# A change to a kernel

A Trainium2 kernel in Tile. Each change is traced through the code before it is run; then its result is given, and at the end why.

## The inputs

From the reference program:

~~~python
D_MODEL = 1024
BATCH = 1
SEQ = 512
DEPTH = 2
CHUNK = 64
N_A_LAYERS = max(1, DEPTH // 2)
N_B_LAYERS = DEPTH - N_A_LAYERS
A_HEADS = 16
A_HEAD_DIM = D_MODEL // A_HEADS
A_LEFT_CHUNKS = 8
A_BAND = (A_LEFT_CHUNKS + 1) * CHUNK
A_MAX_REL = 2 * CHUNK
B_HEADS = 16
B_NOPE_DIM = 64
B_ROPE_DIM = 32
B_V_DIM = 64
B_Q_LORA = 384
B_KV_LORA = 256
ROPE_THETA = 10000.0
Q_BLOCK = 128
FFN_DIM = 2816
CONV_WIDTH = 3
NORM_EPS = 1e-6
NEG_INF = -1e30
DEPTH_2 = 1
EPS = 1e-6
DA_HEADS = 8
DA_HEAD_DIM = 64
DA_WIDTH = DA_HEADS * 2 * DA_HEAD_DIM
ML_HEADS = 4
ML_WIDTH = D_MODEL
ML_HEAD_DIM = ML_WIDTH // ML_HEADS
CONV_WIDTH_2 = 4
D_FF = 2816
FFN_RES = 0.5
N_MOD = 9
_drawn_inputs = setup_inputs
def setup_inputs(seed=0):
    out = dict(first_inputs(seed))
    for name, value in second_inputs(seed + 1).items():
        if name != "x":
            out[name + "_2"] = value
    return out
def setup_inputs(seed=0):
    import zlib
    import numpy as np
    out = dict(_drawn_inputs(seed))
    spreads = {}
    factors = {'norm1_g': 8.0,
     'norm2_g': 5.805,
     'kv_mod_b': 8.0,
     'kv_norm_g': 8.0,
     'b_kv_lat_norm_g': 8.0,
     'b_q_norm_g': 8.0,
     'f_conv_b': 6.303,
     'final_g': 2.865,
     'lambda_q1_2': 45.939,
     'lambda_k1_2': 64.0,
     'lambda_q2_2': 14.592,
     'g_subln_2': 50.846,
     'conv_b_2': 8.0,
     'ml_skip_2': 95.714,
     'g_mlnorm_2': 79.021,
     'g_ff2_2': 11.09,
     'g_ff1_2': 5.992}
    for name, (base, spread) in spreads.items():
        noise = np.random.default_rng([zlib.crc32(name.encode()), seed]).standard_normal(out[name].shape)
        drawn = base * np.exp(spread * noise) if base else spread * noise
        out[name] = __import__('jax').numpy.asarray(drawn.astype(out[name].dtype))
    for name, factor in factors.items():
        out[name] = (out[name] * factor).astype(out[name].dtype)
    return out
~~~

## The kernel

This version passes the check below. Parts that the changes do not touch are left out, as marked.

~~~python
import math
from contextlib import ExitStack
import numpy as np
import concourse.bass as bass
import concourse.tile as tile
from concourse import mybir
from concourse.masks import make_identity
from concourse._compat import with_exitstack
F32 = mybir.dt.float32
F32R = mybir.dt.float32r
I32 = mybir.dt.int32
AF = mybir.ActivationFunctionType
ALU = mybir.AluOpType
PSUM = bass.MemoryType.PSUM
T = 512
P = 128
D = 1024
KD = 8
FF = 2816
KF = 22
CH = 64
NCH = T // CH
EPS = 1e-6
NEG = -1e30
BIG = 3.0e38
PARTS = [(0, 8), (8, 16), (16, 20)]
TAIL = 2
_COLS = [
    ("mod_b0", 48), ("mod_b1", 48), ("kv_mod_b", 16), ("b_ada", 72),
    ("norm1_g0", 8), ("norm1_g1", 8), ("norm2_g0", 8), ("norm2_g1", 8),
    ("kv_norm_g", 8), ("lat_g", 2), ("q_norm_g", 3), ("final_g", 8),
    ("cw0", 132), ("cb0", 44), ("cw1", 132), ("cb1", 44),
    ("g_ff1", 8), ("g_mix", 8), ("g_ff2", 8), ("g_final", 8),
    ("g_subln", 1), ("conv_w", 32), ("conv_b", 8), ("ml_skip", 8),
    ("g_mlnorm", 8), ("inv_freq", 1), ("b_if", 1), ("dcm", 8),
]
_OFF = {}
# ... lines 38 to 41 left out
NPAR = _n
def _blocks(w):
    k, n = w.shape
    return np.ascontiguousarray(
        w.reshape(k // P, P, n // P, P).transpose(2, 1, 0, 3).reshape(n // P, P, k)
    )
def _group(b, g):
    n, p, k = b.shape
    return np.ascontiguousarray(b.reshape(n // g, g, p, k).transpose(0, 2, 1, 3).reshape(n // g, p, g * k))
def _slab(w, cols, kts):
    k, n = w.shape
    a = w.reshape(k // P // kts, kts, P, n // cols, cols).transpose(3, 0, 2, 1, 4)
    return np.ascontiguousarray(a.reshape(n // cols, k // P // kts, P, kts * cols))
def _tail(w):
    return _group(_blocks(w[-TAIL * P:]), 4)
def _rows(w, k0, k1, g):
    return _group(_blocks(w[k0 * P:k1 * P]), g)
def _down(o, name, w):
    o[name + "0"] = _rows(w, 0, 8, 1)
    o[name + "1"] = _rows(w, 8, 16, 1)
    o[name + "2"] = _rows(w, 16, 20, 2)
    o[name + "t"] = _tail(w)
def _consts():
# ... lines 65 to 78 left out
    scanm = np.ascontiguousarray(np.stack([
        np.tile(np.where(first, 0.0, 1.0), (4, 1)), np.tile(np.where(first, NEG, 0.0), (4, 1)),
# ... lines 81 to 98 left out
def layout(i):
# ... lines 100 to 130 left out
    o["wkr"] = _blocks(np.tile(i["b_wkr"], (1, 4)))
# ... lines 132 to 154 left out
    o["wpb"] = _blocks(i["w_proj_b_2"][0])
    o["wout"], o["woutt"] = _rows(i["w_out_2"][0], 0, 6, 1), _tail(i["w_out_2"][0])
    o["lam"] = np.ascontiguousarray(np.concatenate(
        [i[f"lambda_{n}_2"] for n in ("q1", "k1", "q2", "k2")], 0))
    return o
FULL = slice(0, T)
HALVES = (slice(0, T // 2), slice(T // 2, T))
class _Norm:
    def __init__(self, k, gs, sh):
        self.k, self.gs, self.sh = k, gs, sh
        self.accs = [k.tmp(tag="acc", bufs=3) for _ in range(2)]
        self.r, self.t = k.norm_tmps()
        self.u = [k.hl(k.gp, "u", 16) for _ in range(KD)]
    def stat(self, j, cs, fast=False):
        k = self.k
        if fast:
            ins = k.sq(self.accs[1], j, k.h[j], cs, first=j == 0)
        else:
            ins = k.sq(self.accs[j // 4], j, k.h[j], cs, eng=None if j // 4 else k.nc.gpsimd, first=j % 4 == 0)
        if j == 0 and cs.start == 0:
            k.lnexp(ins)
    def sums(self, cs):
        return self.k.colsum([(a, self.k.ones) for a in self.accs], cs)
    def apply(self, cs):
        k = self.k
        k.rsqrt(self.r, self.sums(cs), D, cs, self.t)
        self.write(cs)
    def write(self, cs):
        for j in range(KD):
            self.k.norm_mod(self.k.h[j], self.r, self.gs[:, j:j + 1], self.sh[:, j:j + 1], *self.u[j], cs)
class _Norm2(_Norm):
    def __init__(self, k, g, gs, sh):
        super().__init__(k, gs, sh)
        self.g = g
        self.gg = k.gp.tile([P, 8], F32, tag="gs", bufs=3, name="gg")
        k.nc.vector.tensor_tensor(self.gg, g, gs, ALU.mult)
        self.accs2 = [self.accs.pop(), k.tmp(tag="acc", bufs=3)]
        self.r1 = k.tmp(tag="rr", bufs=2)
    def stat(self, j, cs):
        k = self.k
        ins = k.sq(self.accs[0], j, k.h[j], cs, first=j == 0)
        if j == 0 and cs.start == 0:
            k.lnexp(ins)
        k.sq(self.accs2[j // 4], j, k.h[j], cs, self.g[:, j:j + 1], eng=None if j // 4 else k.nc.gpsimd,
             first=j % 4 == 0)
    def apply(self, cs):
        k, nc = self.k, self.k.nc
        ps = k.colsum([(a, k.epsones) for a in self.accs] + [(a, k.ones) for a in self.accs2], cs)
        k.rsqrt(self.r, ps, D, cs, self.t, eps=(k.eps2, EPS * EPS))
        for j in range(KD):
            k.norm_mod(k.h[j], self.r, self.gg[:, j:j + 1], self.sh[:, j:j + 1], *self.u[j], cs)
    def finish(self):
        k, nc = self.k, self.k.nc
        for cs in HALVES:
            k.rsqrt(self.r1, self.sums(cs), D, cs, self.t)
        for j in range(KD):
            h = k.h[j]
            nc.vector.scalar_tensor_tensor(h, h, self.g[:, j:j + 1], self.r1, ALU.mult, ALU.mult)
class _NormOut(_Norm):
    def __init__(self, k, g):
        self.k, self.g = k, g
        self.accs = [k.tmp(tag="acc", bufs=3) for _ in range(2)]
        self.r, self.t = k.norm_tmps()
    def write(self, cs):
        k, nc = self.k, self.k.nc
        for j in range(KD):
            h = k.h[j][:, cs]
            nc.vector.scalar_tensor_tensor(h, h, self.g[:, j:j + 1], self.r[:, cs], ALU.mult, ALU.mult)
            nc.sync.dma_start(k.out[j][:, cs], h)
class _K:
    def __init__(self, ctx, tc, a, out, dbg=None):
        self.tc, self.nc, self.a, self.out = tc, tc.nc, a, out
        self.dbg = dbg
        pool = lambda name, **k: ctx.enter_context(tc.tile_pool(name=name, bufs=1, **k))
        self.gp = pool("gp")
        self.ps = pool("ps", space=PSUM)
        self.dp = pool("dp", space=bass.MemoryType.DRAM)
        self.bg = []
    def col(self, name, j=0, n=1):
        return self.par[:, _OFF[name] + j: _OFF[name] + j + n]
    def tmp(self, shape=(P, T), dt=F32, tag="tmp", bufs=6):
        return self.gp.tile(list(shape), dt, tag=tag, bufs=bufs, name=tag)
    def pg(self, n=T, tag="g"):
        return self.ps.tile([P, n], F32, tag=tag, bufs={"g": 3, "s": 2, "t": 2, "o": 1}[tag], name="ps_" + tag)
    def wload(self, ap, n=1024):
        nc = self.nc
        r = self.gp.tile([P, 1024], F32, tag="wr", bufs=4, name="wr")
        nc.sync.dma_start(r[:, :n], ap)
        h = self.gp.tile([P, 1024], F32R, tag="wh", bufs=3, name="wh")
        l = self.gp.tile([P, 1024], F32R, tag="wl", bufs=3, name="wl")
        nc.scalar.copy(h[:, :n], r[:, :n])
        nc.vector.tensor_tensor(l[:, :n], r[:, :n], h[:, :n].bitcast(F32), ALU.subtract)
        return h, l
    def mm3(self, ps, wh, wl, xh, xl, start, stop):
        mm = self.nc.tensor.matmul
        mm(ps, wh, xh, start=start, stop=False)
        mm(ps, wh, xl, start=False, stop=False)
        mm(ps, wl, xh, start=False, stop=stop)
    def gemm(self, w, acts, off=0, tag="g"):
        ps = self.pg(tag=tag)
        n = len(acts)
        for k, (xh, xl) in enumerate(acts):
            s = slice(off + k * P, off + k * P + P)
            self.mm3(ps, w[0][:, s], w[1][:, s], xh, xl, k == 0, k == n - 1)
        return ps
    def split(self, src, h, l):
        self.nc.scalar.copy(h, src)
        self.nc.vector.tensor_tensor(l, src, h.bitcast(F32), ALU.subtract)
    def hl(self, pool, tag, bufs, src=None):
        h = pool.tile([P, T], F32R, tag=tag, bufs=bufs, name=tag + "h")
        l = pool.tile([P, T], F32R, tag=tag, bufs=bufs, name=tag + "l")
        if src is not None:
            self.split(src, h, l)
        return h, l
    def run_bg(self, n):
        for _ in range(min(n, len(self.bg))):
            self.bg.pop(0)()
    def sq(self, acc, j, src, cs=FULL, scale=1.0, eng=None, first=False):
        nc = self.nc
        if first:
            return nc.scalar.activation(acc[:, cs], src[:, cs], AF.Square, scale=scale)
        s = self.tmp(tag="sq", bufs=2)
        ins = nc.scalar.activation(s[:, cs], src[:, cs], AF.Square, scale=scale)
        (eng or nc.vector).tensor_tensor(acc[:, cs], acc[:, cs], s[:, cs], ALU.add)
        return ins
    def colsum(self, accs, cs=FULL, tag="s"):
        ps = self.pg(tag=tag)[:, :cs.stop - cs.start]
        for n, (acc, w) in enumerate(accs):
            self.nc.tensor.matmul(ps, w, acc[:, cs], start=n == 0, stop=n == len(accs) - 1)
        return ps
    def lnexp(self, ins):
        with self.tc.issue_after(ins.ins):
            self.preload = self.nc.scalar.preload_act_table_set("natural_log_exp_and_others")
    def rsqrt(self, r, ms, dim, cs, tmp, eps=None):
        nc = self.nc
        r, t = r[:, cs], tmp[:, cs]
        with self.tc.issue_after(self.preload.ins):
            nc.scalar.activation(r, ms, AF.Ln, bias=eps[0] if eps else self.eps, scale=1.0 / dim)
            nc.scalar.activation(r, r, AF.Exp, scale=-0.5)
        nc.vector.scalar_tensor_tensor(t, r, -0.5 / dim, r, ALU.mult, ALU.mult)
        nc.vector.scalar_tensor_tensor(t, ms, (eps[1] if eps else EPS) * dim, t, ALU.add, ALU.mult)
        nc.vector.scalar_tensor_tensor(r, t, 1.5, r, ALU.add, ALU.mult)
    def norm_tmps(self):
        return self.tmp(tag="rr", bufs=2), self.tmp(tag="nt", bufs=1)
    def norm_mod(self, src, r, gs, sh, h, l, cs=FULL):
        nc = self.nc
        t = self.tmp(tag="tn", bufs=2)[:, cs]
        nc.vector.scalar_tensor_tensor(t, src[:, cs], gs, r[:, cs], ALU.mult, ALU.mult)
        if sh is None:
            self.split(t, h[:, cs], l[:, cs])
        else:
            nc.scalar.activation(h[:, cs], t, AF.Identity, bias=sh)
            nc.vector.scalar_tensor_tensor(l[:, cs], t, sh, h[:, cs].bitcast(F32), ALU.add, ALU.subtract)
    def latent_norm(self, src, dim, g):
        acc = self.tmp(tag="acc", bufs=3)
        for j, t in enumerate(src):
            ins = self.sq(acc, j, t, first=j == 0)
            if j == 0:
                self.lnexp(ins)
        r, t = self.norm_tmps()
        self.rsqrt(r, self.colsum([(acc, self.ones)]), dim, FULL, t)
        out = []
        for j, t in enumerate(src):
            x = self.hl(self.gp, "u", 16)
            self.norm_mod(t, r, self.col(g, j), None, *x)
            out.append(x)
        return out
    def tail(self, wname, acts, gate, norm):
        ws = [self.wload(self.a[wname][q]) for q in range(2)]
        for cs in HALVES:
            for j in range(8):
                ps = self.pg(tag="gsgtgstg"[j])[:, :T // 2]
                w, off = ws[j // 4], (j % 4) * TAIL * P
                for k in range(TAIL):
                    s = slice(off + k * P, off + k * P + P)
                    self.mm3(ps, w[0][:, s], w[1][:, s], acts[k][0][:, cs], acts[k][1][:, cs], k == 0, k == TAIL - 1)
                self.resid(j, ps, gate[:, j:j + 1], cs)
                norm.stat(j, cs)
            norm.apply(cs)
    def resid(self, j, ps, g, cs=FULL):
        self.nc.vector.scalar_tensor_tensor(self.h[j][:, cs], ps, g, self.h[j][:, cs], ALU.mult, ALU.add)
    def gemm_halves(self, ws, acts):
        pss = [self.pg() for _ in ws]
        for cs in HALVES:
            for w, ps in zip(ws, pss):
                for k, (xh, xl) in enumerate(acts):
                    s = slice(k * P, k * P + P)
                    self.mm3(ps[:, cs], w[0][:, s], w[1][:, s], xh[:, cs], xl[:, cs], k == 0, k == len(acts) - 1)
        return pss
    def gemv(self, j, cact, bias):
        nc = self.nc
        w = self.gp.tile([P, D], F32, tag="wr", bufs=4, name="wr")
        nc.sync.dma_start(w, self.a["mod"][j])
        nc.vector.tensor_tensor_reduce(w, w, cact, 1.0, 0.0, ALU.mult, ALU.add, accum_out=self.mods[:, j:j + 1])
        nc.vector.tensor_tensor(self.mods[:, j:j + 1], self.mods[:, j:j + 1], bias, ALU.add)
    def gain_scale(self, sc, g):
        nc = self.nc
        o = self.gp.tile([P, 8], F32, tag="gs", bufs=3, name="gs")
        nc.vector.scalar_tensor_tensor(o, sc, 1.0, g, ALU.add, ALU.mult)
        return o
    def softmax(self, pool, s, n, add, scale, pn):
        nc = self.nc
        st = self.gp.tile([P, 4], F32, tag="st", bufs=12, name="st")
        p = pool.tile([P, T], F32, tag="p", bufs=pn, name="p")
        nc.vector.tensor_tensor_reduce(p[:, :n], s[:, :n], add, -scale, BIG, ALU.add, ALU.min, accum_out=st[:, 0:1])
        nc.scalar.activation(p[:, :n], p[:, :n], AF.Exp, bias=st[:, 0:1], scale=-1.0, accum_out=st[:, 1:2])
        nc.vector.reciprocal(st[:, 2:3], st[:, 1:2])
        return p, st
    def head(self, pool, probs, v, m):
        nc = self.nc
        pth = pool.tile([P, 13, P], F32R, tag="pth", bufs=2, name="pth")
        ptl = pool.tile([P, 13, P], F32R, tag="ptl", bufs=2, name="ptl")
# ... lines 367 to 373 left out
        ps = self.pg(tag="o")
# ... lines 375 to 379 left out
    def vsplit(self, pool, src):
        h = pool.tile([P, 4, P], F32R, tag="vs", bufs=4, name="vsh")
        l = pool.tile([P, 4, P], F32R, tag="vs", bufs=4, name="vsl")
        self.split(src, h, l)
        return h, l
    def pair_out(self, pool, dram, p, ps, e):
        if e == 0:
            self.o32 = pool.tile([P, T], F32, tag="o", bufs=2, name="o")
        self.nc.scalar.copy(self.o32[64 * e:64 * e + 64], ps[0:64, :])
        if e == 1 and p < 7:
            self.nc.sync.dma_start(dram[p], self.o32)
    def pairs_back(self, dram):
        oo = []
        for p in range(8):
            if p < 7:
                t = self.tmp(tag="tn", bufs=2)
                self.nc.sync.dma_start(t, dram[p])
            else:
                t = self.o32
            oo.append(self.hl(self.gp, "u", 16, t))
        return oo
    def build(self):
        nc, a, gp = self.nc, self.a, self.gp
        self.ones = gp.tile([P, P], F32, tag="ones", name="ones")
        nc.gpsimd.memset(self.ones, 1.0)
        self.onesr = gp.tile([P, P], F32R, tag="onesr", name="onesr")
        nc.vector.tensor_copy(self.onesr, self.ones)
        self.ident = gp.tile([P, P], F32, tag="ident", name="ident")
        make_identity(nc, self.ident)
        self.eps = gp.tile([P, 1], F32, tag="eps", name="eps")
        nc.gpsimd.memset(self.eps, EPS)
        self.eps2 = gp.tile([P, 1], F32, tag="eps2", name="eps2")
        nc.gpsimd.memset(self.eps2, EPS * EPS)
        self.epsones = gp.tile([P, P], F32, tag="epsones", name="epsones")
        nc.gpsimd.memset(self.epsones, EPS)
        self.par = gp.tile([P, NPAR], F32, tag="par", name="par")
        self.mods = gp.tile([P, 184], F32, tag="mods", name="mods")
        self.mask = gp.tile([P, T], F32, tag="mask", name="mask")
        nc.gpsimd.memset(self.mask, 0.0)
        nc.gpsimd.memset(self.mask[0:64, 448:512], NEG)
        self.h = [gp.tile([P, T], F32, tag=f"h{k}", name=f"h{k}") for k in range(KD)]
        with self.tc.tile_pool(name="ca", bufs=1) as ca:
            cact = ca.tile([P, D], F32, tag="cact", name="cact0")
            for k in range(KD):
                nc.sync.dma_start(self.h[k], a["x"][k])
            nc.sync.dma_start(cact, a["c"][0:1, :].to_broadcast([P, D]))
            nc.sync.dma_start(self.par, a["par"])
            nc.scalar.activation(cact, cact, AF.Silu)
            m0, m1 = (lambda j: self.mods[:, 8 * j:8 * j + 8]), (lambda j: self.mods[:, 48 + 8 * j:56 + 8 * j])
            mk, ada = (lambda j: self.mods[:, 96 + 8 * j:104 + 8 * j]), (lambda j: self.mods[:, 112 + 8 * j:120 + 8 * j])
            norm = self.block_a(cact, m0)
            jobs = [(j, 0, "mod_b0") for j in range(40, 48)] + [(j, 96, "kv_mod_b") for j in range(96, 112)] + \
                   [(j, 48, "mod_b1") for j in range(48, 96)]
            self.bg = self.gemv_jobs(cact, jobs)
            with self.tc.tile_pool(name="pr", bufs=1) as pr:
                self.rope_tables(pr)
                norm = self.conv_ffn(0, norm, m0(5), 4, lambda: self.norm_of("kv_norm_g", mk(1), mk(0)))
                cact = ca.tile([P, D], F32, tag="cact", name="cact1")
                nc.sync.dma_start(cact, a["c"][1:2, :].to_broadcast([P, D]))
                nc.scalar.activation(cact, cact, AF.Silu)
                norm = self.mla(norm, m1)
            self.bg = self.gemv_jobs(cact, [(j, 112, "b_ada") for j in range(112, 184)])
            norm = self.conv_ffn(1, norm, m1(5), 4, lambda: _Norm2(
                self, self.col("final_g", 0, 8), self.gain_scale(ada(1), self.col("g_ff1", 0, 8)), ada(0)))
        norm = self.swiglu("1", norm, ada(2), lambda: self.norm_of("g_mix", ada(4), ada(3)))
        norm = self.mix(norm, ada)
        self.swiglu("2", norm, ada(8), lambda: _NormOut(self, self.col("g_final", 0, 8)))
    def gemv_jobs(self, cact, jobs):
        return [lambda j=j, j0=j0, b=b: self.gemv(j, cact, self.col(b, j - j0)) for j, j0, b in jobs]
    def norm_of(self, g, sc, sh):
        return _Norm(self, self.gain_scale(sc, self.col(g, 0, 8)), sh)
    def dump(self, name, tiles):
        if self.dbg and name in self.dbg:
            for k, t in enumerate(tiles):
                self.nc.sync.dma_start(self.dbg[name][k], t)
    def block_a(self, cact, m0):
        nc, a, gp = self.nc, self.a, self.gp
        gs = gp.tile([P, 8], F32, tag="gs", bufs=3, name="gs")
        norm = _Norm(self, gs, m0(0))
        for k in range(KD):
            norm.stat(k, FULL, fast=True)
        self.rsqrt(norm.r, self.colsum([(norm.accs[1], self.ones)]), D, FULL, norm.t)
        u = norm.u
        with self.tc.tile_pool(name="pa", bufs=1) as pa:
            v32 = pa.tile([P, 4, 1024], F32, tag="v32", name="v32")
            banks = [self.pg(tag=c) for c in "gggsstto"]
            vps = [banks[2 * t:2 * t + 2] for t in range(4)]
            for k in range(KD):
                for j in (8 + k, k):
                    self.gemv(j, cact, self.col("mod_b0", j))
                nc.vector.scalar_tensor_tensor(gs[:, k:k + 1], self.mods[:, 8 + k:9 + k], 1.0,
                                               self.col("norm1_g0", k), ALU.add, ALU.mult)
                h, l = u[k]
                self.norm_mod(self.h[k], norm.r, gs[:, k:k + 1], self.mods[:, k:k + 1], h, l)
                w = self.wload(a["wv"][k])
                for t in range(4):
                    ts = slice(t * P, t * P + P)
                    for c in range(2):
                        cs = slice(c * 512, c * 512 + 512)
                        self.mm3(vps[t][c], h[:, ts], l[:, ts], w[0][:, cs], w[1][:, cs], k == 0, k == KD - 1)
            for t in range(4):
                for c in range(2):
                    cs = slice(c * 512, c * 512 + 512)
                    nc.scalar.copy(v32[:, t, cs], vps[t][c])
            self.bg = self.gemv_jobs(cact, [(j, 0, "mod_b0") for j in range(16, 40)])
            od = [self.dp.tile([P, T], F32, tag=f"oa{p}", name=f"oa{p}") for p in range(7)]
            for p in range(8):
                wq = self.wload(a["wqk"][2 * p])
                ps = self.gemm(wq, u)
                qh, ql = self.hl(pa, "q", 4)
                nc.scalar.activation(qh, ps, AF.Copy, scale=0.125)
                nc.vector.scalar_tensor_tensor(ql, ps, 0.125, qh.bitcast(F32), ALU.mult, ALU.subtract)
                wk = self.wload(a["wqk"][2 * p + 1])
                ps = self.gemm(wk, u)
                kh, kl = self.hl(pa, "k", 4, ps)
                v = self.vsplit(pa, v32[:, :, p * P:p * P + P])
                for e in range(2):
                    b = pa.tile([P, T], F32, tag="b", bufs=2, name="b")
                    nc.sync.dma_start(b, a["bias"][2 * p + e])
                    nc.gpsimd.memset(b[0:64, 448:512], NEG)
                    rs = slice(64 * e, 64 * e + 64)
                    def probs(i):
                        n = P * (i + 1)
                        s = self.pg(tag="s")
                        qs = slice(i * P, i * P + P)
                        self.mm3(s[:, :n], qh[rs, qs], ql[rs, qs], kh[rs, :n], kl[rs, :n], True, True)
                        pr, st = self.softmax(pa, s, n, b[:, 384 - P * i:512], 1.0, 4)
                        nc.vector.tensor_scalar(pr[:, :n], pr[:, :n], st[:, 2:3], None, ALU.mult)
                        return pr
                    self.pair_out(pa, od, p, self.head(pa, probs, [x[:, :, rs] for x in v], 64), e)
                self.run_bg(3)
            out = self.branch_out(pa, od, "wo", m0(2), lambda: self.norm_of("norm2_g0", m0(4), m0(3)))
        self.dump("ha", self.h)
        return out
    def branch_out(self, pool, od, w, gate, mk_norm):
        oo = self.pairs_back(od)
        for j in range(8):
            x = self.wload(self.a[w][j], 768)
            self.resid(j, self.gemm(x, oo[:6]), gate[:, j:j + 1])
        norm = mk_norm()
        self.tail(w + "t", oo[6:], gate, norm)
        return norm
    def conv_ffn(self, l, norm, gate, nbg, mk_norm):
        nc, a, gp = self.nc, self.a, self.gp
        u = norm.u
        cw = lambda tap, j: self.col(f"cw{l}", 44 * tap + j)
        def hidden(pf, f, hid):
            ws = [self.wload(a[f"fin{l}"][f + KF * half]) for half in range(2)]
            pss = self.gemm_halves(ws, u) if f == 0 else None
            y = []
            for half in range(2):
                j = f + KF * half
                ps = pss[half] if pss else self.gemm(ws[half], u)
                t = pf.tile([P, T], F32, tag="cv", bufs=6, name="cv")
                nc.scalar.activation(t, ps, AF.Identity, bias=self.col(f"cb{l}", j), scale=cw(2, j))
                nc.vector.scalar_tensor_tensor(t[:, 1:], ps[:, :T - 1], cw(1, j), t[:, 1:], ALU.mult, ALU.add)
                nc.vector.scalar_tensor_tensor(t[:, 2:], ps[:, :T - 2], cw(0, j), t[:, 2:], ALU.mult, ALU.add)
                y.append(t)
            nc.scalar.activation(y[0], y[0], AF.Silu)
            nc.vector.tensor_tensor(y[0], y[0], y[1], ALU.mult)
            hid.append(self.hl(pf, "hid", 24, y[0]))
            self.run_bg(nbg)
        norm = self.ffn(hidden, f"fout{l}", gate, mk_norm)
        self.dump(f"hf{l}", self.h)
        return norm
    def ffn(self, hidden, wd, gate, mk_norm):
        with self.tc.tile_pool(name="pf", bufs=1) as pf:
            for pi, (f0, f1) in enumerate(PARTS):
                hid = []
                for f in range(f0, f1):
                    hidden(pf, f, hid)
                if pi == 2:
                    last = []
                    for f in range(f1, KF):
                        hidden(pf, f, last)
                n, g = f1 - f0, 8 // (f1 - f0)
                for j in range(8):
                    if j % g == 0:
                        w = self.wload(self.a[f"{wd}{pi}"][j // g])
                    self.resid(j, self.gemm(w, hid, (j % g) * n * P), gate[:, j:j + 1])
            self.run_bg(1000)
            norm = mk_norm()
            self.tail(wd + "t", last, gate, norm)
        return norm
    def rope(self, pool, ps, cos, sin, h, l):
        nc = self.nc
        s = pool.tile([P, T], F32, tag="rt", bufs=2, name="rt")
        nc.vector.stream_shuffle(s, ps, [(j + 16) % 32 for j in range(32)])
        t = pool.tile([P, T], F32, tag="rt", bufs=2, name="rt")
        nc.vector.tensor_tensor(t, ps, cos, ALU.mult)
        nc.vector.tensor_tensor(s, s, sin, ALU.mult)
        nc.vector.tensor_tensor(t, t, s, ALU.add)
        self.split(t, h, l)
    def rope_tables(self, pr):
        nc, a = self.nc, self.a
        hpi = pr.tile([P, 1], F32, tag="hpi", name="hpi")
        nc.gpsimd.memset(hpi, math.pi / 2)
        sgn = pr.tile([P, 1], F32, tag="sgn", name="sgn")
        nc.gpsimd.memset(sgn, 1.0)
        for g in range(4):
            nc.gpsimd.affine_select(sgn[32 * g:32 * g + 32], sgn[32 * g:32 * g + 32], pattern=[[0, 1]],
                                    compare_op=ALU.is_ge, fill=-1.0, base=-16, channel_multiplier=1)
        self.cos = pr.tile([P, T], F32, tag="cos", name="cos")
        self.sin = pr.tile([P, T], F32, tag="sin", name="sin")
        with self.tc.tile_pool(name="pq", bufs=1) as pool:
            pi32 = pool.tile([P, T], I32, tag="pos", name="pos")
            nc.sync.dma_start(pi32, a["pos"].to_broadcast([P, T]))
            ang = pool.tile([P, T], F32, tag="ang", name="ang")
            nc.vector.tensor_copy(ang, pi32)
            nc.vector.tensor_scalar(ang, ang, self.col("inv_freq"), None, ALU.mult)
            n = pool.tile([P, T], F32, tag="n", name="n")
            magic = 12582912.0
            nc.vector.tensor_scalar(n, ang, 1.0 / (2 * math.pi), magic, ALU.mult, ALU.add)
            nc.vector.tensor_scalar(n, n, -magic, None, ALU.add)
            c1 = 6.28125
            c2 = float(np.float32(round((2 * math.pi - c1) * 2 ** 21) / 2 ** 21))
            c3 = float(np.float32(2 * math.pi - c1 - c2))
            for c in (c1, c2, c3):
                nc.vector.scalar_tensor_tensor(ang, n, -c, ang, ALU.mult, ALU.add)
            lim = float(np.nextafter(np.float32(math.pi), np.float32(0)))
            nc.vector.tensor_scalar(ang, ang, lim, -lim, ALU.min, ALU.max)
            nc.scalar.activation(n, ang, AF.Abs)
            nc.scalar.activation(self.cos, n, AF.Sin, bias=hpi, scale=-1.0)
            nc.scalar.activation(self.sin, ang, AF.Sin)
            nc.vector.tensor_scalar(self.sin, self.sin, sgn, None, ALU.mult)
    def mla(self, norm, m1):
        nc, a, gp = self.nc, self.a, self.gp
        with self.tc.tile_pool(name="pm", bufs=1) as pm:
# ... lines 608 to 611 left out
            for ps in self.gemm_halves(ws, u):
                t = pm.tile([P, T], F32, tag="k", bufs=4, name="lat")
# ... lines 614 to 623 left out
            for j in range(3):
                w = self.wload(a["wdq"][j])
                t = pm.tile([P, T], F32, tag="q", bufs=4, name="lat")
# ... lines 627 to 629 left out
            v32 = pm.tile([P, 4, 1024], F32, tag="v32", name="v32")
# ... lines 631 to 642 left out
            od = [self.dp.tile([P, T], F32, tag=f"ob{p}", name=f"ob{p}") for p in range(7)]
            for p in range(8):
# ... lines 645 to 654 left out
                for e in range(2):
# ... lines 656 to 658 left out
                    def probs(i):
                        n = P * (i + 1)
                        s = self.pg(tag="s")
                        qs = slice(i * P, i * P + P)
                        self.mm3(s[:, :n], qn[0][rs, qs], qn[1][rs, qs], kn[0][rs, :n], kn[1][rs, :n], True, False)
                        self.mm3(s[:, :n], qr[0][rr, qs], qr[1][rr, qs], kr[0][rr, :n], kr[1][rr, :n], False, True)
                        pr, st = self.softmax(pm, s, n, self.mask[:, 384 - P * i:512], scale, 4)
                        nc.vector.tensor_scalar(pr[:, :n], pr[:, :n], st[:, 2:3], None, ALU.mult)
                        return pr
                    self.pair_out(pm, od, p, self.head(pm, probs, [x[:, :, rs] for x in v], 64), e)
            out = self.branch_out(pm, od, "bwo", m1(2), lambda: self.norm_of("norm2_g1", m1(4), m1(3)))
        self.dump("hm", self.h)
        return out
    def swiglu(self, n, norm, gt, mk_norm):
        nc, a, gp = self.nc, self.a, self.gp
        u = norm.u
        hg = gp.tile([P, 8], F32, tag="hg", bufs=2, name="hg")
        nc.vector.tensor_scalar(hg, gt, 0.5, None, ALU.mult)
        def hidden(pf, f, hid):
            if f == 1 and isinstance(norm, _Norm2):
                norm.finish()
            ws = [self.wload(a[f"w{n}{c}"][f]) for c in "gu"]
            pss = self.gemm_halves(ws, u) if f == 0 else [self.gemm(w, u) for w in ws]
            t = pf.tile([P, T], F32, tag="cv", bufs=4, name="cv")
            nc.scalar.activation(t, pss[0], AF.Silu)
            nc.vector.tensor_tensor(t, pss[1], t, ALU.mult)
            hid.append(self.hl(pf, "hid", 24, t))
        out = self.ffn(hidden, f"w{n}d", hg, mk_norm)
        self.dump(f"hs{n}", self.h)
        return out
    def mix(self, norm, ada):
        nc, a, gp = self.nc, self.a, self.gp
        u = norm.u
        with self.tc.tile_pool(name="px", bufs=1) as px:
            mg = self.diff(u, px)
            self.mlstm(u, mg)
            mm = [self.hl(gp, "u", 16, mg[k]) for k in range(8)]
            gt = ada(5)
            for j in range(8):
                w = self.wload(a["wout"][j], 768)
                self.resid(j, self.gemm(w, mm[:6]), gt[:, j:j + 1])
            norm = self.norm_of("g_ff2", ada(7), ada(6))
            self.tail("woutt", mm[6:], gt, norm)
        self.dump("hx", self.h)
        return norm
    def mlstm(self, u, mg):
        nc, a, gp = self.nc, self.a, self.gp
        dram = {n: [self.dp.tile([P, T], F32, tag=f"{n}{j}", name=f"{n}{j}") for j in range(8)]
                for n in ("mq", "mk", "mv", "xc", "so", "sg")}
        with self.tc.tile_pool(name="pl", bufs=1) as pl:
            plc = pl.tile([4, 7 * P], F32, tag="plc", name="plc")
            nc.sync.dma_start(plc, a["pl"])
            tri = pl.tile([P, P], F32, tag="tri", name="tri")
            nc.sync.dma_start(tri, a["tri"])
            slr = [pl.tile([P, T], F32, tag="slr", bufs=2, name="slr") for _ in range(2)]
            for q in range(2):
                nc.sync.dma_start(slr[q], a["slr"][q])
            brow = pl.tile([4, T], F32, tag="brow", name="brow")
            with self.tc.tile_pool(name="pp", bufs=1) as pp:
                self.ml_prep(pp, u, dram, plc, slr, brow)
            with self.tc.tile_pool(name="ph", bufs=1) as ph:
                self.ml_heads(ph, mg, dram, plc, tri, slr, brow)
    def ml_prep(self, pp, u, dram, plc, slr, b):
        nc, a = self.nc, self.a
        wr = self.gp.tile([P, 1024], F32, tag="wr", bufs=4, name="wif32")
        wif32 = wr[:, :960].rearrange("p (k c) -> p k c", c=40)
        nc.gpsimd.memset(wr[:, :960], 0.0)
        nc.sync.dma_start(wif32[:, :, 0:8], a["wif"])
        nc.sync.dma_start(wif32[:, :, 32:40], a["wif"])
        wif = pp.tile([P, 24, 40], F32R, tag="wifr", name="wifr")
        nc.scalar.copy(wif, wif32)
        nc.vector.tensor_tensor(wif[:, :, 32:40], wif32[:, :, 32:40], wif[:, :, 0:8].bitcast(F32), ALU.subtract)
        big = lambda: pp.tile([P, T], F32, tag="stg", bufs=5, name="stg")
# ... lines 732 to 766 left out
    def ml_gates(self, pp, gps, plc, slr, b):
        nc, a = self.nc, self.a
        row = lambda tag: pp.tile([8, T], F32, tag=tag, name=tag)
        gl = row("gl_")
        nc.scalar.copy(gl, gps[32:40, :])
        gt = row("gt")
# ... lines 773 to 783 left out
        nc.scalar.activation(e1, e1, AF.Ln, bias=1.0)
# ... lines 785 to 789 left out
        sml = pp.tile([4, 32], F32, tag="sml", name="sml")
# ... lines 791 to 801 left out
        dz = pp.tile([P, 24], F32, tag="dz", name="dz")
# ... lines 803 to 806 left out
        ps = self.pg(tag="s")
        nc.tensor.matmul(ps, plc[:, 0:P], ig, start=True, stop=True)
        nc.vector.tensor_tensor(slr[0], ps, slr[0], ALU.add)
        ps = self.pg(tag="s")
# ... lines 811 to 813 left out
    def ml_heads(self, ph, mg, dram, plc, tri, slr, b):
        nc, a, gp = self.nc, self.a, self.gp
        def back(n, j, tag="qkv", bufs=6):
            t = ph.tile([P, T], F32, tag=tag, bufs=bufs, name=tag)
            nc.sync.dma_start(t, dram[n][j])
            return t
        y = []
        for h in range(4):
# ... lines 822 to 835 left out
            for j in range(4):
# ... lines 837 to 845 left out
                wt = ph.tile([P, T], F32, tag="wt", bufs=2, name="wt")
# ... lines 847 to 867 left out
            et = ph.tile([P, T], F32, tag="dt", bufs=2, name="et")
            nc.scalar.activation(et, em, AF.Exp)
            dt = ph.tile([P, T], F32, tag="dt", bufs=2, name="dt")
# ... lines 871 to 874 left out
            for e in range(2):
                t = ph.tile([P, T], F32, tag="y", bufs=8, name="y")
# ... lines 877 to 900 left out
    def diff(self, u, px):
        nc, a, gp = self.nc, self.a, self.gp
        ya = []
        y32 = [px.tile([P, T], F32, tag="mg", bufs=8, name="y") for _ in range(8)]
        with self.tc.tile_pool(name="pd", bufs=1) as pd:
            cos = pd.tile([P, T], F32, tag="cos", name="cos")
            sin = pd.tile([P, T], F32, tag="sin", name="sin")
            nc.sync.dma_start(cos, a["ropec"][0])
            nc.sync.dma_start(sin, a["ropec"][1])
            lv = pd.tile([P, 4, 64], F32, tag="lv", name="lv")
            for j in range(4):
                nc.sync.dma_start(lv[:, j], a["lam"][j:j + 1, :].to_broadcast([P, 64]))
            lc = pd.tile([P, 4], F32, tag="lc", name="lc")
# ... lines 914 to 919 left out
            gsub = pd.tile([P, 1], F32, tag="gsub", name="gsub")
            nc.vector.tensor_scalar(gsub, self.col("g_subln"), 0.8, None, ALU.mult)
            for hd in range(8):
                if hd % 2 == 0:
                    ws = [self.wload(a["dv"][hd // 2, kk]) for kk in range(2)]
                    v32 = pd.tile([P, 4, 256], F32, tag="v32", bufs=1, name="v32")
# ... lines 926 to 956 left out
                sq = pd.tile([P, T], F32, tag="hn", bufs=2, name="hs")
                nc.scalar.activation(sq, ops, AF.Square)
                r = pd.tile([P, T], F32, tag="hn", bufs=2, name="hr")
# ... lines 960 to 962 left out
        mg = []
        with self.tc.tile_pool(name="pc", bufs=1) as pc:
            yas = [self.hl(pc, "yh", 16, y) for y in y32]
            for j in range(8):
                w = self.wload(a["wga"][j])
                t = pc.tile([P, T], F32, tag="sg", bufs=2, name="sg")
                nc.scalar.activation(t, self.gemm(w, u), AF.Sigmoid)
                w = self.wload(a["wpa"][j])
                m = px.tile([P, T], F32, tag="mg", bufs=8, name="mg")
# ... lines 972 to 974 left out
@with_exitstack
def body(ctx, tc, a, out, dbg=None):
    _K(ctx, tc, a, out, dbg).build()
def kernel(**inputs):
# ... lines 979 to 982 left out
    aps = {
        n: nc.dram_tensor(n, v.shape, mybir.dt.from_np(v.dtype), kind="ExternalInput").ap()
        for n, v in arrays.items()
    }
    out = nc.dram_tensor("out_0_dram", (KD, P, T), F32, kind="ExternalOutput").ap()
# ... lines 988 to 993 left out
~~~

## The check

Each version is built for the chip and then run in the instruction-level simulator with its race detector on. The run must end, and the outputs must be finite and agree with the reference within bounds. A version can fail by a data race, a semaphore race, a deadlock, NaN or inf, wrong values, a read of memory that it has not written, or a refusal by the build. The simulator fills memory that was never written with NaN and refuses most reads of bytes that still belong to an earlier tile. Tile gives a tile its slot at its first write; tiles of one tag take their slots in the order in which the code first writes them, while other ready work may be reordered; a deadlock over slots is found when the kernel is built.

## Change 1, to the kernel above

~~~diff
--- before.py
+++ after.py
@@ -26,8 +26,8 @@
 PARTS = [(0, 8), (8, 16), (16, 20)]
 TAIL = 2
 _COLS = [
-    ("mod_b0", 48), ("mod_b1", 48), ("kv_mod_b", 16), ("b_ada", 72),
-    ("norm1_g0", 8), ("norm1_g1", 8), ("norm2_g0", 8), ("norm2_g1", 8),
+    ("mod_b0", 48), ("norm1_g0", 8), ("mod_b1", 48), ("kv_mod_b", 16), ("b_ada", 72),
+    ("norm1_g1", 8), ("norm2_g0", 8), ("norm2_g1", 8),
     ("kv_norm_g", 8), ("lat_g", 2), ("q_norm_g", 3), ("final_g", 8),
     ("cw0", 132), ("cb0", 44), ("cw1", 132), ("cb1", 44),
     ("g_ff1", 8), ("g_mix", 8), ("g_ff2", 8), ("g_final", 8),
@@ -181,7 +181,11 @@
         self.write(cs)
     def write(self, cs):
         for j in range(KD):
-            self.k.norm_mod(self.k.h[j], self.r, self.gs[:, j:j + 1], self.sh[:, j:j + 1], *self.u[j], cs)
+            self.one(j, self.gs, cs)
+    def one(self, j, gs, cs):
+        k = self.k
+        k.norm_mod(k.h[j], self.r, gs[:, j:j + 1], self.sh[:, j:j + 1], *self.u[j], cs,
+                   k.nc.gpsimd if j % 2 else k.nc.vector)
 class _Norm2(_Norm):
     def __init__(self, k, g, gs, sh):
         super().__init__(k, gs, sh)
@@ -202,7 +206,7 @@
         ps = k.colsum([(a, k.epsones) for a in self.accs] + [(a, k.ones) for a in self.accs2], cs)
         k.rsqrt(self.r, ps, D, cs, self.t, eps=(k.eps2, EPS * EPS))
         for j in range(KD):
-            k.norm_mod(k.h[j], self.r, self.gg[:, j:j + 1], self.sh[:, j:j + 1], *self.u[j], cs)
+            self.one(j, self.gg, cs)
     def finish(self):
         k, nc = self.k, self.k.nc
         for cs in HALVES:
@@ -296,15 +300,16 @@
         nc.vector.scalar_tensor_tensor(r, t, 1.5, r, ALU.add, ALU.mult)
     def norm_tmps(self):
         return self.tmp(tag="rr", bufs=2), self.tmp(tag="nt", bufs=1)
-    def norm_mod(self, src, r, gs, sh, h, l, cs=FULL):
+    def norm_mod(self, src, r, gs, sh, h, l, cs=FULL, eng=None):
         nc = self.nc
+        eng = eng or nc.vector
         t = self.tmp(tag="tn", bufs=2)[:, cs]
         nc.vector.scalar_tensor_tensor(t, src[:, cs], gs, r[:, cs], ALU.mult, ALU.mult)
         if sh is None:
             self.split(t, h[:, cs], l[:, cs])
         else:
             nc.scalar.activation(h[:, cs], t, AF.Identity, bias=sh)
-            nc.vector.scalar_tensor_tensor(l[:, cs], t, sh, h[:, cs].bitcast(F32), ALU.add, ALU.subtract)
+            eng.scalar_tensor_tensor(l[:, cs], t, sh, h[:, cs].bitcast(F32), ALU.add, ALU.subtract)
     def latent_norm(self, src, dim, g):
         acc = self.tmp(tag="acc", bufs=3)
         for j, t in enumerate(src):
@@ -319,15 +324,23 @@
             self.norm_mod(t, r, self.col(g, j), None, *x)
             out.append(x)
         return out
-    def tail(self, wname, acts, gate, norm):
-        ws = [self.wload(self.a[wname][q]) for q in range(2)]
+    def tail_weights(self, pool, tag, wname):
+        nc = self.nc
+        w = pool.tile([P, 4, 1024], F32R, tag=tag, name="tw")
+        for q in range(2):
+            r = self.gp.tile([P, 1024], F32, tag="wr", bufs=4, name="wr")
+            nc.sync.dma_start(r, self.a[wname][q])
+            self.split(r, w[:, q], w[:, 2 + q])
+        return w
+    def tail(self, tw, acts, gate, norm):
         for cs in HALVES:
             for j in range(8):
                 ps = self.pg(tag="gsgtgstg"[j])[:, :T // 2]
-                w, off = ws[j // 4], (j % 4) * TAIL * P
+                q, off = j // 4, (j % 4) * TAIL * P
                 for k in range(TAIL):
                     s = slice(off + k * P, off + k * P + P)
-                    self.mm3(ps, w[0][:, s], w[1][:, s], acts[k][0][:, cs], acts[k][1][:, cs], k == 0, k == TAIL - 1)
+                    self.mm3(ps, tw[:, q, s], tw[:, 2 + q, s], acts[k][0][:, cs], acts[k][1][:, cs],
+                             k == 0, k == TAIL - 1)
                 self.resid(j, ps, gate[:, j:j + 1], cs)
                 norm.stat(j, cs)
             norm.apply(cs)
@@ -419,12 +432,10 @@
         nc.gpsimd.memset(self.mask[0:64, 448:512], NEG)
         self.h = [gp.tile([P, T], F32, tag=f"h{k}", name=f"h{k}") for k in range(KD)]
         with self.tc.tile_pool(name="ca", bufs=1) as ca:
-            cact = ca.tile([P, D], F32, tag="cact", name="cact0")
+            cact = self.c_act(ca, 0)
+            nc.sync.dma_start(self.par[:, :56], a["par"][:, :56])
             for k in range(KD):
-                nc.sync.dma_start(self.h[k], a["x"][k])
-            nc.sync.dma_start(cact, a["c"][0:1, :].to_broadcast([P, D]))
-            nc.sync.dma_start(self.par, a["par"])
-            nc.scalar.activation(cact, cact, AF.Silu)
+                nc.sync.dma_start(self.h[k][:, HALVES[0]], a["x"][k][:, HALVES[0]])
             m0, m1 = (lambda j: self.mods[:, 8 * j:8 * j + 8]), (lambda j: self.mods[:, 48 + 8 * j:56 + 8 * j])
             mk, ada = (lambda j: self.mods[:, 96 + 8 * j:104 + 8 * j]), (lambda j: self.mods[:, 112 + 8 * j:120 + 8 * j])
             norm = self.block_a(cact, m0)
@@ -434,9 +445,7 @@
             with self.tc.tile_pool(name="pr", bufs=1) as pr:
                 self.rope_tables(pr)
                 norm = self.conv_ffn(0, norm, m0(5), 4, lambda: self.norm_of("kv_norm_g", mk(1), mk(0)))
-                cact = ca.tile([P, D], F32, tag="cact", name="cact1")
-                nc.sync.dma_start(cact, a["c"][1:2, :].to_broadcast([P, D]))
-                nc.scalar.activation(cact, cact, AF.Silu)
+                cact = self.c_act(ca, 1)
                 norm = self.mla(norm, m1)
             self.bg = self.gemv_jobs(cact, [(j, 112, "b_ada") for j in range(112, 184)])
             norm = self.conv_ffn(1, norm, m1(5), 4, lambda: _Norm2(
@@ -444,6 +453,18 @@
         norm = self.swiglu("1", norm, ada(2), lambda: self.norm_of("g_mix", ada(4), ada(3)))
         norm = self.mix(norm, ada)
         self.swiglu("2", norm, ada(8), lambda: _NormOut(self, self.col("g_final", 0, 8)))
+    def c_act(self, ca, j):
+        nc = self.nc
+        row = ca.tile([1, D], F32, tag="crow", name="crow")
+        nc.sync.dma_start(row, self.a["c"][j:j + 1, :])
+        nc.scalar.activation(row, row, AF.Silu)
+        c = ca.tile([P, D], F32, tag="cact", name="cact")
+        for q in range(2):
+            s = slice(q * 512, q * 512 + 512)
+            ps = self.pg()
+            nc.tensor.matmul(ps, self.ones[0:1, :], row[:, s], start=True, stop=True)
+            nc.scalar.copy(c[:, s], ps)
+        return c
     def gemv_jobs(self, cact, jobs):
         return [lambda j=j, j0=j0, b=b: self.gemv(j, cact, self.col(b, j - j0)) for j, j0, b in jobs]
     def norm_of(self, g, sc, sh):
@@ -456,27 +477,38 @@
         nc, a, gp = self.nc, self.a, self.gp
         gs = gp.tile([P, 8], F32, tag="gs", bufs=3, name="gs")
         norm = _Norm(self, gs, m0(0))
-        for k in range(KD):
-            norm.stat(k, FULL, fast=True)
-        self.rsqrt(norm.r, self.colsum([(norm.accs[1], self.ones)]), D, FULL, norm.t)
         u = norm.u
         with self.tc.tile_pool(name="pa", bufs=1) as pa:
             v32 = pa.tile([P, 4, 1024], F32, tag="v32", name="v32")
-            banks = [self.pg(tag=c) for c in "gggsstto"]
-            vps = [banks[2 * t:2 * t + 2] for t in range(4)]
-            for k in range(KD):
+            def modulation(k):
                 for j in (8 + k, k):
                     self.gemv(j, cact, self.col("mod_b0", j))
                 nc.vector.scalar_tensor_tensor(gs[:, k:k + 1], self.mods[:, 8 + k:9 + k], 1.0,
                                                self.col("norm1_g0", k), ALU.add, ALU.mult)
+            for cs in HALVES:
+                for k in range(KD):
+                    if cs.start:
+                        nc.sync.dma_start(self.h[k][:, cs], a["x"][k][:, cs])
+                    norm.stat(k, cs, fast=True)
+                self.rsqrt(norm.r, self.colsum([(norm.accs[1], self.ones)], cs), D, cs, norm.t)
+                if not cs.start:
+                    modulation(0)
+                    w = self.wload(a["wv"][0])
+            nc.sync.dma_start(self.par[:, 56:], a["par"][:, 56:])
+            banks = [self.pg(tag=c) for c in "gggsstto"]
+            vps = [banks[2 * t:2 * t + 2] for t in range(4)]
+            for k in range(KD):
+                if k:
+                    modulation(k)
+                    w = self.wload(a["wv"][k])
                 h, l = u[k]
-                self.norm_mod(self.h[k], norm.r, gs[:, k:k + 1], self.mods[:, k:k + 1], h, l)
-                w = self.wload(a["wv"][k])
-                for t in range(4):
-                    ts = slice(t * P, t * P + P)
-                    for c in range(2):
-                        cs = slice(c * 512, c * 512 + 512)
-                        self.mm3(vps[t][c], h[:, ts], l[:, ts], w[0][:, cs], w[1][:, cs], k == 0, k == KD - 1)
+                for q, cs in enumerate(HALVES):
+                    norm.one(k, gs, cs)
+                    for t in (2 * q, 2 * q + 1):
+                        ts = slice(t * P, t * P + P)
+                        for c in range(2):
+                            ns = slice(c * 512, c * 512 + 512)
+                            self.mm3(vps[t][c], h[:, ts], l[:, ts], w[0][:, ns], w[1][:, ns], k == 0, k == KD - 1)
             for t in range(4):
                 for c in range(2):
                     cs = slice(c * 512, c * 512 + 512)
@@ -512,12 +544,13 @@
         self.dump("ha", self.h)
         return out
     def branch_out(self, pool, od, w, gate, mk_norm):
+        tw = self.tail_weights(pool, "v32", w + "t")
         oo = self.pairs_back(od)
         for j in range(8):
             x = self.wload(self.a[w][j], 768)
             self.resid(j, self.gemm(x, oo[:6]), gate[:, j:j + 1])
         norm = mk_norm()
-        self.tail(w + "t", oo[6:], gate, norm)
+        self.tail(tw, oo[6:], gate, norm)
         return norm
     def conv_ffn(self, l, norm, gate, nbg, mk_norm):
         nc, a, gp = self.nc, self.a, self.gp
@@ -549,6 +582,7 @@
                 for f in range(f0, f1):
                     hidden(pf, f, hid)
                 if pi == 2:
+                    tw = self.tail_weights(pf, "tw", wd + "t")
                     last = []
                     for f in range(f1, KF):
                         hidden(pf, f, last)
@@ -559,7 +593,7 @@
                     self.resid(j, self.gemm(w, hid, (j % g) * n * P), gate[:, j:j + 1])
             self.run_bg(1000)
             norm = mk_norm()
-            self.tail(wd + "t", last, gate, norm)
+            self.tail(tw, last, gate, norm)
         return norm
     def rope(self, pool, ps, cos, sin, h, l):
         nc = self.nc
@@ -694,11 +728,12 @@
             self.mlstm(u, mg)
             mm = [self.hl(gp, "u", 16, mg[k]) for k in range(8)]
             gt = ada(5)
+            tw = self.tail_weights(px, "tw", "woutt")
             for j in range(8):
                 w = self.wload(a["wout"][j], 768)
                 self.resid(j, self.gemm(w, mm[:6]), gt[:, j:j + 1])
             norm = self.norm_of("g_ff2", ada(7), ada(6))
-            self.tail("woutt", mm[6:], gt, norm)
+            self.tail(tw, mm[6:], gt, norm)
         self.dump("hx", self.h)
         return norm
     def mlstm(self, u, mg):
~~~

### Trace

1. Hunks in order.
 - `_COLS` moves `norm1_g0` behind `mod_b0`, so parameter columns shift.
 - `one` wraps `norm_mod` and picks GpSimd for odd j. `_Norm2.apply` calls it with `gg`, and `norm_mod` gains `eng`.
 - `tail_weights` makes one F32R tile [P, 4, 1024]. `tail` indexes it.
 - `build` loads the first 56 columns of `par` and the first halves of `h`. `c_act` broadcasts the c row by matmul, with tags `crow`, `cact` and PSUM tag g.
 - `block_a` computes its statistics by halves and loads the second halves of `h` and the rest of `par` later.
 - `branch_out` takes tag `v32` for tail weights. `ffn` and `mix` take tag `tw` in `pf` and `px`.

2. Parameter columns. `mod_b0` occupies 0..47 and `norm1_g0` 48..55, so `par[:, :56]` covers both. Which columns are read before the second load? Only `modulation(0)` stands before it: `gemv` reads `self.col("mod_b0", j)` with j 8 and 0, and `modulation` reads `self.col("norm1_g0", 0)`, column 48; the later calls stay within columns 0..15 and 48..55. The load of `par[:, 56:]` stands before the main k loop, and the first printed use of a later column is `norm_of("norm2_g0", ...)`. `col` goes through `_OFF`. The packing in `layout` is left out; nothing printed uses a numeric column. Both slices meet at 56, so no column is left unwritten.

3. `c_act`. `row` is [1, 1024] F32, written whole by a DMA and then Silu. For q=0, `ones[0:1, :]` is [1, 128] and `row[:, 0:512]` is [1, 512]; the output is [128, 512] fp32, exactly one 2 KiB bank. q=1 takes 512..1023. Both operands start at partition 0 and K=1. Each output is 1.0 times the row, so cact holds silu(c) in every partition. `self.ones` is written by `memset` before the call. ScalarE evacuates PSUM to SBUF, which is legal, and each bank gets one start=True matmul.

4. The second `c_act(ca, 1)` reuses `crow` and `cact`, one slot each. Does the old cact still have readers? Its last are the background `gemv` jobs, run by `self.run_bg(nbg)` inside `conv_ffn(0)`, which precedes the call. The two copies out of tag g wait for that release, and those gemvs need DMA and VectorE only, not the held g banks. No cycle appears.

5. Statistics in `block_a`. Trip cs=0..255, k=0: `first` writes `acc[:, 0:256]` by Square, and `lnexp` runs because cs.start is 0. For k=1..7, add. `colsum` gives [128, 256], and `rsqrt` writes `r[:, 0:256]`, using `self.preload`, which now exists. Trip cs=256..511: each h half is DMAed just before its Square; k=0 writes the other acc half afresh. `lnexp` is skipped, while Square, Ln, Exp and the copies between bring no other function. `accs[0]` is not read on this path, and every column of r has its writer before use.

6. Value loop. At k=0 `w` comes from the `if not cs.start` branch and `modulation(0)` has filled `gs[:, 0:1]` and mods 0 and 8. At k=3 both are produced in the loop; at k=7 likewise. For q=0, `one` writes u columns 0..255, and t=0,1 read 0..127 and 128..255. For q=1, t=2,3 read 256..511. No column is read ahead of its write. `norm.sh` is `m0(0)`, so its column k is `mods[:, k:k+1]`, matching the old argument.

7. PSUM order. Banks follow g,g,g,s,s,t,t,o. First writes at k=0 go t=0 c=0,1, t=1 c=0,1, then t=2 and t=3: the order in which they were made. Earlier users of g and s are finished by ScalarE or VectorE reads that do not depend on these banks. Eight open groups own eight banks, so no start flag clears another group's bits.

8. Ring `wr`, four slots: gemv 8, gemv 0 and the wv raw load take three before the loop. Their readers need cact, mods and wh/wl slots only. `wh` holds one tile across the second statistics pass, out of three. That clears the ring.

9. GpSimd on odd j: `eng.scalar_tensor_tensor(l[:, cs], t, sh, h[:, cs].bitcast(F32), ...)`. The t, h, l operands are `gp` tiles and sh is a `mods` column, so all are SBUF and the ban on PSUM is respected. Cross-partition reach is absent. h comes from ScalarE and t from VectorE; Tile supplies those waits. For j=1 and j=3 the next write into the same `tn` slot waits for the Pool reader. The Trainium skill does not say whether this opcode with an F32R output is accepted on GpSimd. This remains a risk, not a shown fault.

10. `tail_weights`. The source `_tail` gives two slabs [P, 1024]. q=0 fills w[:, 0] and w[:, 2]; q=1 fills w[:, 1] and w[:, 3]. In `tail`, j=0 reads q=0, 0..255; j=5 reads q=1, off 256; j=7 reads off 768..1023. High is `tw[:, q]`, low is `tw[:, 2 + q]`. The pairing is exact.

11. Tag `v32` in `branch_out`: the old F32 tile has the same 16384 bytes. Its visible last reader is `vsplit` at p=7, before the new tile is written, so its release depends on nothing later. The mla reads are partly left out. In `ffn` the `tw` tile is made once per pool, at pi=2, and in `mix` after `mlstm`.

12. Space, in bytes, from printed tags. gp: ones, onesr, ident, epsones 2048; par 688 columns 2752; mods 736; mask 2048; h 16384; acc, sq, tn, rr, nt 20480; u 32768; wr, wh, wl 40960; small tiles about 600. That is 118784. ca grows to 8192, because a one-row tile still reserves its bytes on all partitions: 126976. In block_a, pa is 16384+8192+8192+4096+8192+26624+8192+4096 = 83968, giving 210944. The Trainium skill's SBUF page gives about 208 KiB usable, so about 1,900 remain.

13. conv_ffn(0): 126976, pr 4160, pf 12288+49152+16384 = 77824, together 208960. It fits by about 3,900. In mla the printed tags v32, k, q, p, pth, ptl, vs, o make 79872, giving 211008; `rope` scratch of 4096 would bring 215104 if it stands in the same scope, but those lines are left out. In `mix`, `tw` adds 16384 to px; whether it is counted during `diff` and `mlstm` depends on the allocator, and their tags are partly hidden. These two totals cannot be formed, so they stay the main danger.

14. Weighing. No printed line gives a race, an unwritten read, a wrong index or a cycle. The open points are space in mla and mix, and the GpSimd opcode; both would be build refusals. The riskiest new access is the split use of u by halves, closed by `for t in (2 * q, 2 * q + 1)`. The forecast is a pass, with a refusal for space as the main alternative.

Verdict before the run: it passes the check (chance of passing: 62 in 100).

### Result

The version was refused by the build.

~~~text
ValueError: I-279: Engine Pool is invalid for TensorScalarPtr instruction. Must be DVE. A scalar_tensor_tensor runs only on the Vector engine (DVE), and the compiler refuses the program. Use nc.vector.scalar_tensor_tensor
  line 441, in build: norm = self.block_a(cact, m0)
  line 506, in block_a: norm.one(k, gs, cs)
  line 187, in one: k.norm_mod(k.h[j], self.r, gs[:, j:j + 1], self.sh[:, j:j + 1], *self.u[j], cs,
  line 312, in norm_mod: eng.scalar_tensor_tensor(l[:, cs], t, sh, h[:, cs].bitcast(F32), ALU.add, ALU.subtract)
~~~

## Trying a fix

Step 9 raised the opcode as a risk; the build settles it. Line 312 asks Pool for `scalar_tensor_tensor`, which the message allows only on DVE. The frames run from `block_a` line 506 through `one`, so the first refused call is at k=1, where `j % 2` picks `nc.gpsimd`. `_Norm.write` and `_Norm2.apply` share that path. GpSimd must get an opcode it accepts. `sq` already gives it plain `tensor_tensor`, so ScalarE can add `sh` to `t` in place after writing `h`, leaving Pool only the subtraction. Even j keeps the fused VectorE form. Curing `norm_mod` mends all three callers and keeps the odd low halves on GpSimd.

~~~diff
--- before.py
+++ after.py
@@ -186,5 +186,5 @@
         k = self.k
         k.norm_mod(k.h[j], self.r, gs[:, j:j + 1], self.sh[:, j:j + 1], *self.u[j], cs,
-                   k.nc.gpsimd if j % 2 else k.nc.vector)
+                   k.nc.gpsimd if j % 2 else None)
 class _Norm2(_Norm):
     def __init__(self, k, g, gs, sh):
@@ -303,5 +303,4 @@
     def norm_mod(self, src, r, gs, sh, h, l, cs=FULL, eng=None):
         nc = self.nc
-        eng = eng or nc.vector
         t = self.tmp(tag="tn", bufs=2)[:, cs]
         nc.vector.scalar_tensor_tensor(t, src[:, cs], gs, r[:, cs], ALU.mult, ALU.mult)
@@ -310,5 +309,9 @@
         else:
             nc.scalar.activation(h[:, cs], t, AF.Identity, bias=sh)
-            eng.scalar_tensor_tensor(l[:, cs], t, sh, h[:, cs].bitcast(F32), ALU.add, ALU.subtract)
+            if eng:
+                nc.scalar.activation(t, t, AF.Identity, bias=sh)
+                eng.tensor_tensor(l[:, cs], t, h[:, cs].bitcast(F32), ALU.subtract)
+            else:
+                nc.vector.scalar_tensor_tensor(l[:, cs], t, sh, h[:, cs].bitcast(F32), ALU.add, ALU.subtract)
     def latent_norm(self, src, dim, g):
         acc = self.tmp(tag="acc", bufs=3)
~~~

No `scalar_tensor_tensor` reaches Pool any more. The low half is still t + sh minus h, and `t` is overwritten only after `h` has been made from it, in the same slot, so no space is added. An F32R output of a GpSimd `tensor_tensor` has no printed precedent. The refusal came early, so the space totals of mla and mix, left open by the trace, may still hide a second fault. A pass is somewhat more likely. Chance of passing: 66 in 100.

The patched version was refused by the build.

~~~text
ValueError: Not enough space for pool "pm" with 82 kb per partition, max_allocated=0 in MemoryType.SB. There was 79.78125 kb per partition left
  Pool allocated at kernel.py:644
  line 1027, in kernel: body(tc, aps, out)
~~~

### A second try, on top of the first

The first fault is gone: no message names the Pool opcode. A second one shows, which it hid. Pool `pm` needs 82 kb and 79.78125 kb is left, 2.21875 kb short. It opens inside `ca` and `pr`. `c_act` added the `crow` tag to `ca`, and its one-row [1, D] F32 tile takes 4 kb on every partition beside the 4 kb of `cact`. Without it 83.78125 kb is left. The row needs only brief room, so a `wr` slot of the same 4 kb serves. The same slip stands in `mix`: `tw` adds 16 kb to `px`, which is open throughout `diff` and `mlstm`, leaving about 60 kb for `pd`, likely too little beside its left-out tags. A pool opened after `mlstm` avoids that.

~~~diff
--- before.py
+++ after.py
@@ -459,5 +459,5 @@
     def c_act(self, ca, j):
         nc = self.nc
-        row = ca.tile([1, D], F32, tag="crow", name="crow")
+        row = self.gp.tile([P, D], F32, tag="wr", bufs=4, name="wr")[0:1, :]
         nc.sync.dma_start(row, self.a["c"][j:j + 1, :])
         nc.scalar.activation(row, row, AF.Silu)
@@ -732,10 +732,11 @@
             mm = [self.hl(gp, "u", 16, mg[k]) for k in range(8)]
             gt = ada(5)
-            tw = self.tail_weights(px, "tw", "woutt")
-            for j in range(8):
-                w = self.wload(a["wout"][j], 768)
-                self.resid(j, self.gemm(w, mm[:6]), gt[:, j:j + 1])
-            norm = self.norm_of("g_ff2", ada(7), ada(6))
-            self.tail(tw, mm[6:], gt, norm)
+            with self.tc.tile_pool(name="pt", bufs=1) as pt:
+                tw = self.tail_weights(pt, "tw", "woutt")
+                for j in range(8):
+                    w = self.wload(a["wout"][j], 768)
+                    self.resid(j, self.gemm(w, mm[:6]), gt[:, j:j + 1])
+                norm = self.norm_of("g_ff2", ada(7), ada(6))
+                self.tail(tw, mm[6:], gt, norm)
         self.dump("hx", self.h)
         return norm
~~~

Moving the row gives `pm` 1.78125 kb to spare, and `px` returns to 16 kb during `diff` and `mlstm`. The row takes the first of the four `wr` slots, then two gemv weights and the first wv load fill the rest. The row is released once its two matmuls have read it, and they wait for none of those three, so no cycle forms. Left-out lines, slot order elsewhere and the F32R write by GpSimd remain the risks. A pass is likely. Chance of passing: 80 in 100.

The patched version passed the check.

The run confirms a build and a simulated pass; the patched version was not run on a chip. The patch cures both faults for the check. It gives up `tw`'s own place in `px`, lends a `wr` slot to the row, and adds a ScalarE instruction for each odd low half. The `mix` hunk guessed at the left-out tags of `pd`; no run tested it alone, so it is not proven needed.

## Why change 1 failed

The rule that decides the first refusal is the build's: `scalar_tensor_tensor` belongs to the Vector engine. Before the change, `norm_mod` named `nc.vector` outright, and that fixed engine protected the line.

The second refusal has another rule: a pool is sized by all its tags, a one-row tile costs its bytes on every partition, and pools that are open together must fit. With `ca` 8192 and `pr` 4160 over `gp` 118784, the printed tags of the pools below `pm` come to 131136 bytes. `pm` brings 83968, so the sum is 215104, beyond the about 208 KiB that the Trainium skill's SBUF page gives as usable. The message's own figures, 83968 asked and 81696 left, are 2272 over. Before the change `ca` took 4096 less, 211008 by the same count, and that margin protected `mla`.

On a chip. The build refuses this version, so no program exists and nothing reaches a chip.

On a chip. The build refuses this version, so no program exists and nothing reaches a chip.

The trace in hindsight. Step 9 reached the line and quoted it. It checked memory, partitions and waits, then left the opcode as "a risk, not a shown fault", with the F32R output beside it, which the passing run shows to be no obstacle in a Pool `tensor_tensor`. What went unchecked was the change of engine for that opcode: every other printed `scalar_tensor_tensor` is on `nc.vector`, and the only elementwise arithmetic that the printed lines of the old kernel gave Pool was the `tensor_tensor` in `sq`. That contrast was a strong warning, though only the rule stated in the message settles it.

Step 13 came closest to the second fault. It called space "the main danger" and gave 215104 for mla "if it stands in the same scope", meaning the `rope` scratch. The message's 82 kb for `pm` is exactly 79872 + 4096 bytes, so it bears out the part of that total that belongs to `pm`. `self.rope_tables(pr)` makes its own scratch in a pool of its own; `rope` had no printed caller, and a helper that takes a pool and is called only from left-out lines deserved its 4096 bytes in the forecast. Both dangers were named, and step 14 still forecast a pass.

The total for mix stays open: the patched version moves `tw` to `pt`, and no run kept it in `px` with `pm` mended.

To carry over. When a change makes the engine of an existing instruction a parameter, check that exact opcode against each engine it can now reach: moving `scalar_tensor_tensor` from `nc.vector` to `nc.gpsimd` is refused by the build, while the plain `tensor_tensor` used in this kernel on Pool is accepted. When it adds a tag to a pool, even for one row, add its bytes to every pool that opens inside, here `pm` inside `ca`.
